# Attention group combine through a DRAM coefficient table, residual stream spilled to DRAM between the mixing and expert stages, and a second staging buffer for routing weights

A Trainium2 kernel in Tile, reviewed for correctness before it was run.

## The reference

~~~python
import math
import jax
import jax.numpy as jnp
from jax import lax
import numpy as np
D_MODEL = 1024
BATCH = 1
SEQ = 512
DEPTH = 1
EPS = 1e-6
NEG_INF = -1e30
DN_HEADS = 4
DN_DK = 128
DN_DV = 128
DN_KEY_W = DN_HEADS * DN_DK
DN_VAL_W = DN_HEADS * DN_DV
DN_CONV = 4
DN_CHUNK = 64
N_DIR = 2
DA_GROUPS = ((128, 1), (512, 4), (2048, 16))
DA_HEADS = 4
DA_HD = 128
DA_W = len(DA_GROUPS) * DA_HEADS * DA_HD
RP_BUCKETS = 32
RP_MAX_DIST = 1024
PEER_HEADS = 8
PEER_NKEYS = 128
PEER_QDIM = 256
PEER_TOPK = 16
PEER_EXPERTS = PEER_NKEYS * PEER_NKEYS
PEER_TOKEN_BLOCK = 128
IN_WIDTHS = (DN_KEY_W, DN_KEY_W, DN_VAL_W, DN_VAL_W, N_DIR * DN_HEADS, N_DIR * DN_HEADS,
             DA_W, DA_W, DA_W, D_MODEL, D_MODEL)
kernel_name = 'hybrid_deltanet_dilated_peer_encoder'
def rmsnorm(x, g):
    xf = x.astype(jnp.float32)
    y = xf * lax.rsqrt(jnp.mean(xf * xf, axis=-1, keepdims=True) + EPS)
    return (y * g.astype(jnp.float32)).astype(x.dtype)
def l2norm(x):
    return x * lax.rsqrt(jnp.sum(x * x, axis=-1, keepdims=True) + EPS)
def split_columns(t, widths):
    out, start = [], 0
    for w in widths:
        out.append(t[..., start:start + w])
        start += w
    return out
def centred_depthwise_conv(x, w):
    k, c = w.shape
    left = k // 2
    return lax.conv_general_dilated(x, w[:, None, :], window_strides=(1,), padding=[(left, k - 1 - left)],
                                    dimension_numbers=('NWC', 'WIO', 'NWC'), feature_group_count=c)
def gated_delta_rule(q, k, v, g, beta):
    r, s, dk = q.shape
    dv = v.shape[-1]
    c = DN_CHUNK
    n = s // c
    q = (q * (dk ** -0.5)).reshape(r, n, c, dk)
    k = k.reshape(r, n, c, dk)
    v = v.reshape(r, n, c, dv)
    beta = beta.reshape(r, n, c)
    gcum = jnp.cumsum(g.reshape(r, n, c), axis=-1)
    diff = gcum[..., :, None] - gcum[..., None, :]
    lower = jnp.tril(jnp.ones((c, c), dtype=bool))
    strict = jnp.tril(jnp.ones((c, c), dtype=bool), -1)
    decay = jnp.where(lower, jnp.exp(jnp.where(lower, diff, 0.0)), 0.0)
    kb = k * beta[..., None]
    lmat = jnp.where(strict, jnp.einsum('rnid,rnjd->rnij', kb, k) * decay, 0.0)
    amat = jnp.eye(c, dtype=jnp.float32) + lmat
    rhs = jnp.concatenate([v * beta[..., None], kb * jnp.exp(gcum)[..., None]], axis=-1)
    sol = lax.linalg.triangular_solve(amat, rhs, left_side=True, lower=True, unit_diagonal=True)
    u, w = sol[..., :dv], sol[..., dv:]
    intra = jnp.einsum('rnid,rnjd->rnij', q, k) * decay
    q_dec = q * jnp.exp(gcum)[..., None]
    k_dec = k * jnp.exp(gcum[..., -1:] - gcum)[..., None]
    g_last = jnp.exp(gcum[..., -1])
    def step(state, inp):
        u_i, w_i, intra_i, qd_i, kd_i, gl_i = inp
        v_new = u_i - jnp.einsum('rcd,rde->rce', w_i, state)
        out = jnp.einsum('rcd,rde->rce', qd_i, state) + jnp.einsum('rij,rje->rie', intra_i, v_new)
        state = state * gl_i[:, None, None] + jnp.einsum('rcd,rce->rde', kd_i, v_new)
        return state, out
    xs = tuple(jnp.moveaxis(a, 1, 0) for a in (u, w, intra, q_dec, k_dec, g_last))
    _, out = lax.scan(step, jnp.zeros((r, dk, dv), jnp.float32), xs)
    return jnp.moveaxis(out, 0, 1).reshape(r, s, dv)
def deltanet_branch(q, k, v, z, a, b, conv_w, a_log, dt_bias, out_norm):
    bsz, s, _ = q.shape
    f32 = jnp.float32
    qkv = jax.nn.silu(centred_depthwise_conv(jnp.concatenate([q, k, v], axis=-1), conv_w))
    q, k, v = split_columns(qkv, (DN_KEY_W, DN_KEY_W, DN_VAL_W))
    def heads(t, d):
        return t.reshape(bsz, s, DN_HEADS, d).transpose(0, 2, 1, 3).astype(f32)
    def per_dir(t):
        return t.reshape(bsz, s, N_DIR, DN_HEADS).transpose(2, 0, 3, 1).astype(f32)
    q, k, v = l2norm(heads(q, DN_DK)), l2norm(heads(k, DN_DK)), heads(v, DN_DV)
    g = -jnp.exp(a_log.astype(f32))[:, None, :, None] * jax.nn.softplus(per_dir(a) + dt_bias.astype(f32)[:, None, :, None])
    beta = jax.nn.sigmoid(per_dir(b))
    qs = jnp.stack([q, jnp.flip(q, 2)])
    ks = jnp.stack([k, jnp.flip(k, 2)])
    vs = jnp.stack([v, jnp.flip(v, 2)])
    gs = jnp.stack([g[0], jnp.flip(g[1], -1)])
    bs = jnp.stack([beta[0], jnp.flip(beta[1], -1)])
    rows = N_DIR * bsz * DN_HEADS
    o = gated_delta_rule(qs.reshape(rows, s, DN_DK), ks.reshape(rows, s, DN_DK), vs.reshape(rows, s, DN_DV),
                         gs.reshape(rows, s), bs.reshape(rows, s)).reshape(N_DIR, bsz, DN_HEADS, s, DN_DV)
    o = (o[0] + jnp.flip(o[1], 2)).transpose(0, 2, 1, 3)
    o = rmsnorm(o, out_norm) * jax.nn.silu(z.reshape(bsz, s, DN_HEADS, DN_DV).astype(f32))
    return o.reshape(bsz, s, DN_VAL_W)
def t5_bucket(rel):
    half = RP_BUCKETS // 2
    max_exact = half // 2
    n = np.abs(rel)
    large = max_exact + (np.log(np.maximum(n, 1) / max_exact) / math.log(RP_MAX_DIST / max_exact)
                         * (half - max_exact)).astype(np.int64)
    large = np.minimum(large, half - 1)
    return np.where(rel > 0, half, 0) + np.where(n < max_exact, n, large)
def dilated_group_attention(q, k, v, bias_table, window, dil):
    bsz, h, s, hd = q.shape
    side = window // (2 * dil)
    length = s // dil
    nb = -(-length // side)
    padded = nb * side
    def residue_blocks(t):
        t = t.reshape(bsz, h, length, dil, hd).transpose(0, 1, 3, 2, 4)
        t = jnp.pad(t, ((0, 0), (0, 0), (0, 0), (0, padded - length), (0, 0)))
        return t.reshape(bsz, h, dil, nb, side, hd)
    def with_neighbours(t):
        tp = jnp.pad(t, ((0, 0), (0, 0), (0, 0), (1, 1), (0, 0), (0, 0)))
        return jnp.concatenate([tp[:, :, :, :-2], tp[:, :, :, 1:-1], tp[:, :, :, 2:]], axis=4)
    qb = residue_blocks(q)
    kn = with_neighbours(residue_blocks(k))
    vn = with_neighbours(residue_blocks(v)).astype(jnp.float32)
    rel = np.arange(3 * side)[None, :] - side - np.arange(side)[:, None]
    key_idx = np.arange(nb)[:, None, None] * side + np.arange(3 * side)[None, None, :] - side
    valid = (np.abs(rel) <= side)[None] & (key_idx >= 0) & (key_idx < length)
    bias = bias_table.astype(jnp.float32)[:, t5_bucket(rel * dil)]
    scores = jnp.einsum('bhrnqd,bhrnkd->bhrnqk', qb, kn, preferred_element_type=jnp.float32) * (hd ** -0.5)
    scores = jnp.where(valid, scores + bias[None, :, None, None], NEG_INF)
    m = jnp.max(scores, axis=-1, keepdims=True)
    p = jnp.exp(scores - m)
    l = jnp.sum(p, axis=-1)
    o = jnp.einsum('bhrnqk,bhrnkd->bhrnqd', p, vn) / l[..., None]
    lse = m[..., 0] + jnp.log(l)
    o = o.reshape(bsz, h, dil, padded, hd)[:, :, :, :length].transpose(0, 1, 3, 2, 4).reshape(bsz, h, s, hd)
    lse = lse.reshape(bsz, h, dil, padded)[..., :length].transpose(0, 1, 3, 2).reshape(bsz, h, s)
    return o, lse
def dilated_attention_branch(q, k, v, rel_bias):
    bsz, s, _ = q.shape
    def groups(t):
        return t.reshape(bsz, s, len(DA_GROUPS), DA_HEADS, DA_HD).transpose(2, 0, 3, 1, 4)
    qg, kg, vg = groups(q), groups(k), groups(v)
    outs, lses = [], []
    for gi, (window, dil) in enumerate(DA_GROUPS):
        table = rel_bias[:, gi * DA_HEADS:(gi + 1) * DA_HEADS].T
        o, lse = dilated_group_attention(qg[gi], kg[gi], vg[gi], table, window, dil)
        outs.append(o)
        lses.append(lse)
    wts = jax.nn.softmax(jnp.stack(lses), axis=0)
    o = jnp.einsum('gbhs,gbhsd->bhsd', wts, jnp.stack(outs))
    return o.transpose(0, 2, 1, 3).reshape(bsz, s, DA_HEADS * DA_HD)
def peer_ffn(xn, w_q, sub_keys, expert_u, expert_v):
    bsz, s, d = xn.shape
    t = bsz * s
    x2 = xn.reshape(t, d)
    qh = (x2 @ w_q).reshape(t, PEER_HEADS, 2, PEER_QDIM // 2)
    scores = jnp.einsum('thcd,hckd->thck', qh, sub_keys, preferred_element_type=jnp.float32)
    sv, si = lax.top_k(scores, PEER_TOPK)
    cand = sv[..., 0, :, None] + sv[..., 1, None, :]
    cv, ci = lax.top_k(cand.reshape(t, PEER_HEADS, PEER_TOPK * PEER_TOPK), PEER_TOPK)
    i1 = jnp.take_along_axis(si[..., 0, :], ci // PEER_TOPK, axis=-1)
    i2 = jnp.take_along_axis(si[..., 1, :], ci % PEER_TOPK, axis=-1)
    experts = (i1 * PEER_NKEYS + i2).reshape(t, PEER_HEADS * PEER_TOPK)
    gates = jax.nn.softmax(cv, axis=-1).reshape(t, PEER_HEADS * PEER_TOPK)
    def token_block(args):
        xb, eb, gb = args
        act = jax.nn.gelu(jnp.einsum('tkd,td->tk', expert_u[eb], xb, preferred_element_type=jnp.float32))
        return jnp.einsum('tk,tkd->td', act * gb, expert_v[eb].astype(jnp.float32)).astype(xb.dtype)
    nblk = t // PEER_TOKEN_BLOCK
    out = lax.map(token_block, (x2.reshape(nblk, PEER_TOKEN_BLOCK, d),
                                experts.reshape(nblk, PEER_TOKEN_BLOCK, -1),
                                gates.reshape(nblk, PEER_TOKEN_BLOCK, -1)))
    return out.reshape(bsz, s, d)
def setup_inputs(seed: int = 0) -> dict:
    key = jax.random.key(seed)
    ks = jax.random.split(key, 18)
    f32 = jnp.float32
    def normal(k, shape, scale):
        return jax.random.normal(k, shape, f32) * scale
    dt = jnp.exp(jax.random.uniform(ks[5], (DEPTH, N_DIR, DN_HEADS), f32, math.log(1e-3), math.log(1e-1)))
    return {
        'x': normal(ks[0], (BATCH, SEQ, D_MODEL), 1.0),
        'norm_mix': 1.0 + normal(ks[1], (DEPTH, D_MODEL), 0.02),
        'w_in': normal(ks[2], (DEPTH, D_MODEL, sum(IN_WIDTHS)), D_MODEL ** -0.5),
        'dn_conv': normal(ks[3], (DEPTH, DN_CONV, 2 * DN_KEY_W + DN_VAL_W), DN_CONV ** -0.5),
        'dn_a_log': jnp.log(jax.random.uniform(ks[4], (DEPTH, N_DIR, DN_HEADS), f32, 1.0, 16.0)),
        'dn_dt_bias': dt + jnp.log(-jnp.expm1(-dt)),
        'dn_out_norm': 1.0 + normal(ks[6], (DEPTH, DN_DV), 0.02),
        'rel_bias': normal(ks[7], (RP_BUCKETS, len(DA_GROUPS) * DA_HEADS), 0.2),
        'w_branch_dn': normal(ks[8], (DEPTH, DN_VAL_W, D_MODEL), DN_VAL_W ** -0.5),
        'w_branch_da': normal(ks[9], (DEPTH, DA_HEADS * DA_HD, D_MODEL), (DA_HEADS * DA_HD) ** -0.5),
        'w_out': normal(ks[10], (DEPTH, D_MODEL, D_MODEL), D_MODEL ** -0.5),
        'norm_ffn': 1.0 + normal(ks[11], (DEPTH, D_MODEL), 0.02),
        'peer_wq': normal(ks[12], (DEPTH, D_MODEL, PEER_HEADS * PEER_QDIM), D_MODEL ** -0.5),
        'peer_sub_keys': normal(ks[13], (DEPTH, PEER_HEADS, 2, PEER_NKEYS, PEER_QDIM // 2), (PEER_QDIM // 2) ** -0.5),
        'peer_u': normal(ks[14], (DEPTH, PEER_EXPERTS, D_MODEL), D_MODEL ** -0.5),
        'peer_v': normal(ks[15], (DEPTH, PEER_EXPERTS, D_MODEL), PEER_HEADS ** -0.5),
        'norm_final': 1.0 + normal(ks[16], (D_MODEL,), 0.02),
    }
def reference(x, norm_mix, w_in, dn_conv, dn_a_log, dn_dt_bias, dn_out_norm, rel_bias, w_branch_dn,
              w_branch_da, w_out, norm_ffn, peer_wq, peer_sub_keys, peer_u, peer_v, norm_final):
    h = x
    for layer in range(DEPTH):
        xn = rmsnorm(h, norm_mix[layer])
        (dq, dk, dv, dz, da, db, aq, ak, av, gate_dn, gate_da) = split_columns(xn @ w_in[layer], IN_WIDTHS)
        o_dn = deltanet_branch(dq, dk, dv, dz, da, db, dn_conv[layer], dn_a_log[layer], dn_dt_bias[layer],
                               dn_out_norm[layer]).astype(h.dtype)
        o_da = dilated_attention_branch(aq, ak, av, rel_bias).astype(h.dtype)
        merged = (jax.nn.sigmoid(gate_dn) * (o_dn @ w_branch_dn[layer])
                  + jax.nn.sigmoid(gate_da) * (o_da @ w_branch_da[layer]))
        h = h + merged @ w_out[layer]
        h = h + peer_ffn(rmsnorm(h, norm_ffn[layer]), peer_wq[layer], peer_sub_keys[layer],
                         peer_u[layer], peer_v[layer])
    return rmsnorm(h, norm_final)
_drawn_inputs = setup_inputs
def setup_inputs(seed=0):
    import zlib
    import numpy as np
    out = dict(_drawn_inputs(seed))
    spreads = {}
    factors = {'dn_out_norm': 9.537, 'rel_bias': 11.329, 'norm_final': 23.364, 'norm_ffn': 8.916}
    for name, (base, spread) in spreads.items():
        noise = np.random.default_rng([zlib.crc32(name.encode()), seed]).standard_normal(out[name].shape)
        drawn = base * np.exp(spread * noise) if base else spread * noise
        out[name] = jnp.asarray(drawn.astype(out[name].dtype))
    for name, factor in factors.items():
        out[name] = (out[name] * factor).astype(out[name].dtype)
    return out
~~~

## The kernel before

This version passed the check below.

Parts that the change does not touch are left out, as marked.

~~~python
import math
from contextlib import ExitStack
import numpy as np
import concourse.bass as bass
import concourse.tile as tile
from concourse import mybir
F32 = mybir.dt.float32
F32R = mybir.dt.float32r
F16 = mybir.dt.float16
BF16 = mybir.dt.bfloat16
I32 = mybir.dt.int32
U32 = mybir.dt.uint32
AF = mybir.ActivationFunctionType
ALU = mybir.AluOpType
AX = mybir.AxisListType
PSUM = bass.MemoryType.PSUM
DRAM = bass.MemoryType.DRAM
P = 128
T = 512
NT = T // P
D = 1024
KD = D // P
EPS = 1e-6
NEG = -1e30
H = 4
DA = ((128, 1), (512, 4), (2048, 16))
REACH = (64, 64, 31)
WIDE = (384, 256, 256)
PH = 8
NCAND = 50
ROWS = (0, 16, 24, 29, 33, 36, 38, 40, 42)
TOPK = 16
RSQRT_MAGIC = float(0x5F3759DF)
_OFF = {"dq": 0, "dk": 512, "dv": 1024, "z": 1536, "ab": 2048, "aq": 2064, "ak": 3600, "av": 5136,
# ... lines 35 to 47 left out
BLOCKS = _blocks()
# ... lines 49 to 64 left out
def program(tc, a, out):
    nc = tc.nc
    V, S, G, PE = nc.vector, nc.scalar, nc.gpsimd, nc.tensor
    ctx = ExitStack()
    cpool = ctx.enter_context(tc.tile_pool(name="const", bufs=1))
    wpool = ctx.enter_context(tc.tile_pool(name="w", bufs=2))
    dram = ctx.enter_context(tc.tile_pool(name="dram", bufs=1, space=DRAM))
    ident = cpool.tile([P, P], F32, name="ident")
    iota = cpool.tile([P, P], F32, name="iota")
    csrc = a["consts"].rearrange("p (c x) -> p c x", c=6)
    nc.scalar.dma_start(ident, csrc[:, 0, :])
    def rsqrt(pool, dst, src, n, tag):
        t = pool.tile([P, n], F32, name="rt_" + tag, tag="rt_" + tag)
        V.tensor_scalar(dst.bitcast(I32), src.bitcast(I32), -0.5, RSQRT_MAGIC, op0=ALU.mult, op1=ALU.add)
        for _ in range(3):
            V.scalar_tensor_tensor(t, dst, -0.5, dst, op0=ALU.mult, op1=ALU.mult)
            V.tensor_tensor(t, t, src, op=ALU.mult)
            V.scalar_tensor_tensor(dst, t, 1.5, dst, op0=ALU.add, op1=ALU.mult)
    def split(hi, lo, src, scale=None, pin=False):
        if scale is None:
            S.copy(hi, src)
# ... lines 86 to 93 left out
    def wblock(src, shape, wpool=wpool, more=None, pin=False):
        wide = [P, 2048 + 128 * (wpool is w_pool)]
        hi = wpool.tile(wide, F32R, name="whi", tag="whi")
        lo = wpool.tile(wide, F32R, name="wlo", tag="wlo")
        if more is not None:
            hi, lo = (t.rearrange("p (k c) -> p k c", k=KD) for t in (hi, lo))
            split(hi[:, :, 256:], lo[:, :, 256:], more)
            for i in range(2):
                ks = slice(i * 4, (i + 1) * 4)
                raw = wpool.tile([P, 1024], F32, name="raw", tag="raw", bufs=3)
# ... lines 104 to 107 left out
        for i in range(2):
            part = slice(i * 1024, (i + 1) * 1024)
            raw = wpool.tile([P, 1024], F32, name="raw", tag="raw", bufs=3 if wpool is w_pool else 2)
# ... lines 111 to 127 left out
    def mean_square(pool, x, ms, bufs=2):
        sq = pool.tile(list(x.shape), F32, name="sq", tag="sq", bufs=bufs)
        S.activation(sq, x, AF.Square, scale=D ** -0.5, accum_out=ms)
    def inv_rms(pool, ms):
        n, parts = ms.shape[1:]
        tot = pool.tile([P, n], F32, name="tot", tag="tot")
        rs = pool.tile([P, n], F32, name="rs", tag="rs")
# ... lines 135 to 141 left out
    def norm_tile(psum, tag, rs, xin, xn, grow, hi, lo, n):
        tk = slice(n * P, (n + 1) * P)
        for k in range(0, KD, 4):
# ... lines 145 to 147 left out
            ps = psum.tile([P, 4, P], F32, name="psn", tag=tag, bufs=3)
# ... lines 149 to 152 left out
    with ExitStack() as mix:
        xp = mix.enter_context(tc.tile_pool(name="xT", bufs=1))
        psa = mix.enter_context(tc.tile_pool(name="psa", bufs=1, space=PSUM))
        xhi = xp.tile([P, KD, T], F32R, name="xhi")
        xlo = xp.tile([P, KD, T], F32R, name="xlo")
        ones = xp.tile([P, P], F32, name="ones")
        V.memset(ones, 1.0)
        warm = xp.tile([P, 1], F32, name="warm")
        S.activation(warm, ones[:, 0:1], AF.Square)
        cst = xp.tile([P, 4, P], F32, name="cst")
# ... lines 163 to 171 left out
        fill = mix.enter_context(tc.tile_pool(name="fill", bufs=2))
        bctx = ExitStack()
        bp = bctx.enter_context(tc.tile_pool(name="bias", bufs=1))
        g1 = bp.tile([1, D], F32, name="g1")
        rb = bp.tile([32, 12], F32, name="rb")
        oh = bp.tile([32, 321], F32, name="oh")
# ... lines 178 to 180 left out
        bias_d = [dram.tile([4, P, wd], F32, name=f"bias_d{g}") for g, wd in enumerate(WIDE)]
        lines = []
        for g in range(3):
            line = bp.tile([P, H, WIDE[g]], F32, name=f"line{g}")
            G.memset(line, NEG)
            lines.append(line)
        def bias_tables():
            col = 0
            for g in range(3):
# ... lines 190 to 192 left out
                for h0 in range(0, H, 2):
                    ps = psa.tile([P, 2, 256], F32, name="psb", tag="b", bufs=3)
# ... lines 195 to 199 left out
        with tc.tile_pool(name="x0", bufs=4) as x0p:
            grow = [psa.tile([P, 512], F32, name="growp", tag="mm", bufs=2) for _ in range(2)]
# ... lines 202 to 204 left out
            for n in range(NT):
                if n % 2 == 0:
                    mss.append(x0p.tile([P, 2, 2], F32, name="ms", tag="ms"))
                x0 = x0p.tile([P, D], F32, name="x0", tag="x0")
                x0s.append(x0)
                for i in range(2):
# ... lines 211 to 213 left out
                    if n == 1:
                        sq = x0p.tile([P, 512], F32, name="sqv", tag="sqv")
# ... lines 216 to 229 left out
            pdk = [psa.tile([P, T], F32, name="mmc", tag="b", bufs=3) for _ in range(2)]
# ... lines 231 to 235 left out
        def proj_c(w, j, tag="mm", bufs=2):
            ps = psa.tile([P, T], F32, name="mmc", tag=tag, bufs=bufs)
            mm3(ps, wcol(w, j), xhl, KD)
            return ps
        def proj_t(w, sel, rows, n=256):
            ps = psa.tile([P, n], F32, name="mmt", tag="mm", bufs=2)
# ... lines 242 to 245 left out
        d1 = dnctx.enter_context(tc.tile_pool(name="dn1", bufs=1, side="right"))
        oa = dnctx.enter_context(tc.tile_pool(name="oa", bufs=1, side="right")).tile([P, NT, H, P], F32, name="oa")
        convctx = ExitStack()
        dc = convctx.enter_context(tc.tile_pool(name="dnc", bufs=2, side="right"))
        cw = d1.tile([P, 12, 4], F32, name="cw")
        nc.scalar.dma_start(cw, a["dn_conv"].rearrange("p (c j) -> p c j", j=4))
        alog = d1.tile([P, 8], F32, name="alog")
        dtb = d1.tile([P, 8], F32, name="dtb")
        nc.scalar.dma_start(alog, a["dn_a_log"].to_broadcast([P, 8]))
        nc.scalar.dma_start(dtb, a["dn_dt_bias"].to_broadcast([P, 8]))
        wabr = d1.tile([P, KD, 16], F32, name="wabr")
        nc.scalar.dma_start(wabr, a["w_ab"].rearrange("p (k c) -> p k c", k=KD))
        ab = d1.tile([P, NT, 16], F32, name="ab")
        th_d = dram.tile([2, KD, P, T], F32, name="th_d")
        z_d = dram.tile([NT, P, T], F32, name="z_d")
        pa_d = dram.tile([KD, P, T], F32, name="pa_d")
        def z_block(b):
            w = next_block("z", wabr if b == 0 else None)
            for n in range(NT):
                ps = proj_t(w, lambda x: x[:, n * P:(n + 1) * P], P, 256 if b else 272)
                tt = fill.tile([P, T], F32, name="ft", tag="f")
# ... lines 267 to 272 left out
        qT = d1.tile([P, H, T], F32, name="qT")
        kT = d1.tile([P, H, T], F32, name="kT")
        kh = d1.tile([P, NT, H, P], F32, name="kh")
        vh = d1.tile([P, NT, H, P], F32, name="vh")
        osc = d1.tile([P, NT, H], F32, name="osc")
        ssk = d1.tile([P, H, NT], F32, name="ssk")
        ssq = d1.tile([P, H, NT], F32, name="ssq")
        rk = d1.tile([P, H, NT], F32, name="rk")
        rq = d1.tile([P, H, NT], F32, name="rq")
        def conv_silu(ps, c, dst=None):
            y = dc.tile([P, T], F32, name="y", tag="y")
# ... lines 284 to 287 left out
            th = dc.tile([P, T], F32, name="th", tag="th")
# ... lines 289 to 292 left out
        def to_tok(src):
            ps = psa.tile([P, NT, P], F32, name="ptok", tag="a", bufs=3)
# ... lines 295 to 297 left out
        for ty, nm in ((0, "dk"), (1, "dq"), (2, "dv")):
# ... lines 299 to 304 left out
            for pr in range(2):
                w = (wdk, wdk2)[pr] if ty == 0 else next_block(nm)
                for j in range(2):
# ... lines 308 to 319 left out
                    for n in range(NT):
                        junk = dc.tile([P, P], F32, name="junk", tag="junk")
                        S.activation(junk, pt_[:, n, :], AF.Square, accum_out=ss[:, h, n:n + 1])
                    if nm == "dk":
# ... lines 324 to 327 left out
                        pk = psa.tile([P, T], F32, name="pk", tag="a", bufs=3)
# ... lines 329 to 336 left out
        gg = d1.tile([P, NT, 8], F32, name="gg")
        be = d1.tile([P, NT, 8], F32, name="be")
        t8 = d1.tile([P, NT, 8], F32, name="t8")
# ... lines 340 to 351 left out
        gc = d1.tile([P, 2, NT, H], F32, name="gc")
        eg = d1.tile([P, 2, NT, H], F32, name="eg")
        neg = d1.tile([P, 2, NT, H], F32, name="neg")
        gl = d1.tile([P, 2, NT, H], F32, name="gl")
        kd = d1.tile([P, 2, NT, H], F32, name="kd")
        pg = psa.tile([P, 2, 2, NT, H], F32, name="pg", tag="a", bufs=3)
# ... lines 358 to 362 left out
        g_d = dram.tile([2, NT, H * P], F32, name="g_d")
        pgt = psa.tile([32, P], F32, name="pgt", tag="a", bufs=3)
        PE.transpose(pgt, gc.rearrange("p d n h -> p (d n h)"), ident)
        gt_ = d1.tile([32, P], F32, name="gt_")
# ... lines 367 to 375 left out
        m_d = dram.tile([2, NT, P, H * P], F32, name="m_d")
        i_d = dram.tile([2, NT, P, H * P], F32, name="i_d")
# ... lines 378 to 380 left out
        def bank(nm, tag):
            return psa.tile([P, H, P], F32, name=nm, tag=tag, bufs=3)
        b_d = dram.tile([2, 4, NT, H, 32, 32], F32, name="b_d")
        e_d = dram.tile([2, 4, NT, H, 32, 32], F32, name="e_d")
        diag = [slice(32 * b, 32 * b + 32) for b in range(4)]
        with tc.tile_pool(name="dn4", bufs=2, side="right") as d4:
            for n in (0, 3, 1, 2):
# ... lines 388 to 392 left out
                for d in range(2):
                    pgb = d4.tile([P, H, P], F32, name="pgb", tag="pgb")
                    nc.scalar.dma_start(f4(pgb), g_d[d, n:n + 1].to_broadcast([P, H * P]))
                    dt_ = d4.tile([P, H, P], F32, name="dt", tag="dt")
# ... lines 397 to 400 left out
                    mt = d4.tile([P, H, P], F32, name="mt", tag="mt")
                    it = d4.tile([P, H, P], F32, name="it", tag="it")
# ... lines 403 to 409 left out
                    if d == 0:
                        low = d4.tile([P, H, P], F32, name="mtt", tag="mtt")
# ... lines 412 to 414 left out
            lw = d4.tile([P, 32, 32], F32, name="lw", bufs=1)
            xw = d4.tile([P, 32, 32], F32, name="xw", bufs=1)
            tw = d4.tile([P, 16 * 17], F32, name="tw", bufs=1)
# ... lines 418 to 428 left out
        d3 = d2ctx.enter_context(tc.tile_pool(name="dn3", bufs=1, side="right"))
        st = d3.tile([P, 2, H, P], F32, name="state")
        zts = d3.tile([P, 2, H, P], F32, name="zts")
        G.memset(zts, 0.0)
        d2 = d2ctx.enter_context(tc.tile_pool(name="dn2", bufs=2, side="right"))
        onb = d1.tile([P, P], F32, name="onb")
        nc.scalar.dma_start(onb, a["dn_out_norm"].to_broadcast([P, P]))
        ss = d1.tile([P, NT, H], F32, name="ss")
        fs = d1.tile([P, NT, H], F32, name="fs")
        o2 = d1.tile([P, NT, H], F32, name="o2")
        V.tensor_tensor(o2, osc, osc, op=ALU.mult)
        def finish(n):
            z = d2.tile([P, H, P], F32, name="z", tag="z", bufs=1)
            nc.sync.dma_start(z, z_d[n].rearrange("p (h x) -> p h x", h=H))
            for h in range(H):
                junk = d2.tile([P, P], F32, name="junk", tag="ob1", bufs=1)
# ... lines 445 to 453 left out
        for s in range(NT):
            for d in range(2):
                n = (s, NT - 1 - s)[d]
                tk = slice(n * P, (n + 1) * P)
                xt = d2.tile([P, H, P], F32, name="xt", tag="xt")
                yt = d2.tile([P, H, P], F32, name="yt", tag="yt")
                mt = d2.tile([P, H, P], F32, name="mt", tag="mt")
                nc.sync.dma_start(f4(mt), m_d[d, n])
                it = d2.tile([P, H, P], F32, name="it", tag="it", bufs=1)
# ... lines 463 to 469 left out
                for wd in (32, 64):
# ... lines 471 to 475 left out
                    X, Y, Z = blocks(xt), blocks(yt), blocks(zt)
# ... lines 477 to 496 left out
                if s > 0:
# ... lines 498 to 500 left out
                    r_ = d2.tile([P, H, P], F32, name="r_", tag="r_", bufs=1)
# ... lines 502 to 507 left out
                vn = d2.tile([P, H, P], F32, name="vn", tag="vn")
# ... lines 509 to 513 left out
                if s < NT - 1:
                    vk = d2.tile([P, H, P], F32, name="vk", tag="vk", bufs=1)
# ... lines 516 to 532 left out
                if s == 1:
                    base = d2.tile([P, H, P], F32, name="ob1", tag="ob1", bufs=1)
# ... lines 535 to 541 left out
        def gates(which, nm):
            for b in range(4):
                w = next_block(nm)
                for j in range(2):
                    ps = proj_c(w, j)
                    t_ = fill.tile([P, T], F32, name="f", tag="f")
                    S.activation(t_, ps, AF.Tanh, scale=0.5)
                    nc.sync.dma_start(th_d[which, b * 2 + j], t_)
        def branch(src, hi, lo, use):
            for b in range(2):
                w = wblock(src[b], (4, 512))
                for i in range(4):
                    ps = psa.tile([P, T], F32, name="mmb", tag="mm", bufs=2)
# ... lines 555 to 557 left out
        def branch_a():
            d2ctx.close()
            with tc.tile_pool(name="oaT", bufs=1, side="right") as oap:
                def keep(i, ps):
                    t_ = oap.tile([P, T], F32, name="pa", tag="pa", bufs=4)
# ... lines 563 to 565 left out
                oahi = oap.tile([P, H, T], F32R, name="oahi")
                oalo = oap.tile([P, H, T], F32R, name="oalo")
# ... lines 568 to 576 left out
        if True:
            ap1 = mix.enter_context(tc.tile_pool(name="att1", bufs=1))
            ap2 = att.enter_context(tc.tile_pool(name="att2", bufs=2))
            og_d = dram.tile([12, P, T], F32, name="og_d")
            stat_d = dram.tile([T, 8], F32, name="stat_d")
            stats = []
            for g in range(3):
                dil = DA[g][1]
                wk = 256 if g == 0 else P
                stat = ap1.tile([P, NT, 8], F32, name=f"stat{g}")
# ... lines 587 to 590 left out
                for pr in range(2):
                    q = ap2.tile([P, 2, T], F32, name="q", tag="q")
                    k = ap2.tile([P, 2, T], F32, name="k", tag="k")
                    v = ap2.tile([P, 5, 256], F32, name="v", tag="v")
# ... lines 595 to 600 left out
                    for j in range(2):
                        cols = slice(j * P, (j + 1) * P)
                        ps = proj_c(w, j)
                        vT = ap2.tile([P, T], F32, name="vT", tag="vT", bufs=1)
                        S.copy(seen(vT), perm(ps))
                        pvt = psa.tile([P, NT, P], F32, name="pvt", tag="b", bufs=3)
                        if g == 0:
# ... lines 608 to 612 left out
                            pvl = psa.tile([64, P], F32, name="pvl", tag="b", bufs=3)
                            PE.transpose(pvl, vT[:, 448:], ident)
                            S.copy(v[:64, 4, cols], pvl)
                        else:
                            for n in range(NT):
                                PE.transpose(pvt[:, n, :], vT[:, n * P:(n + 1) * P], ident)
                            S.copy(v[:, :NT, cols], pvt)
                    for j in range(2):
                        h = pr * 2 + j
                        bt = ap2.tile([P, wk], F32, name="bt", tag="bt")
# ... lines 623 to 626 left out
                        st = ap2.tile([P, NT, wk], F32, name="st", tag="st", bufs=1)
                        pt_ = ap2.tile([P, NT, wk], F32, name="pt", tag="pt", bufs=1)
                        nm = ap2.tile([P, NT], F32, name="nm", tag="nm")
                        for n in range(NT):
# ... lines 631 to 634 left out
                            if n % 2 == 0:
                                ps = psa.tile([P, 2, 256], F32, name="pss", tag="b", bufs=3)
# ... lines 637 to 645 left out
                        po = psa.tile([P, T], F32, name="po", tag="b", bufs=3)
                        for n in range(NT):
                            halves = [(0, n, n), (1, n + 1, n)] if g == 0 else [(0, n, n)]
                            pp = psa.tile([P, 2, P], F32, name="pp", tag="b", bufs=3)
                            ptT = ap2.tile([P, 2, P], F32, name="ptT", tag="ptT", bufs=3)
                            for b, s, _ in halves:
                                cc0 = 64 if g == 0 and n == 0 and b == 0 else P * b
                                rows = 64 if g == 0 and (n, b) in ((0, 0), (3, 1)) else P
                                PE.transpose(pp[:rows, b, :], pt_[:, n, cc0:cc0 + rows], ident)
                                V.tensor_copy(ptT[:rows, b, :], pp[:rows, b, :])
                                PE.matmul(po[:, P * n:P * (n + 1)], v[:rows, s, j * P:(j + 1) * P],
                                          ptT[:rows, b, :], start=b == 0, stop=b == len(halves) - 1)
                        o_ = ap2.tile([P, T], F32, name="o_", tag="o_", bufs=1)
                        S.copy(perm(o_), seen(po))
                        nc.scalar.dma_start(og_d[g * 4 + h], o_)
                if g == 0:
                    nc.scalar.dma_start(stat_d.rearrange("(n p) e -> p n e", p=P), stat)
                    stat = ap1.tile([P, NT, 8], F32, name="stat0p")
# ... lines 664 to 668 left out
        mx = ap1.tile([P, NT, H], F32, name="mx")
        cg = ap1.tile([P, NT, 3, H], F32, name="cg")
        tl = ap1.tile([P, NT, 3, H], F32, name="tl")
# ... lines 672 to 683 left out
        hp = ctx.enter_context(tc.tile_pool(name="h", bufs=1, side="right"))
        obctx = ExitStack()
        obp = obctx.enter_context(tc.tile_pool(name="ob", bufs=1, side="right"))
        pc = psa.tile([12, NT, P], F32, name="pc", tag="b", bufs=3)
        for n in range(NT):
            PE.transpose(pc[:, n, :], cg[:, n].rearrange("p g h -> p (g h)"), ident)
        cthi = obp.tile([12, NT, P], F32R, name="cthi")
        ctlo = obp.tile([12, NT, P], F32R, name="ctlo")
        split(cthi, ctlo, pc)
        one = obp.tile([12, 12], F32R, name="one")
        S.copy(one, ident[:12, :12])
        obhi = obp.tile([P, H, T], F32R, name="obhi")
        oblo = obp.tile([P, H, T], F32R, name="oblo")
        cmb = obctx.enter_context(tc.tile_pool(name="cmb", bufs=6, side="right"))
        for h in range(H):
            for g in range(3):
                cb = psa.tile([P, NT, P], F32, name="cb", tag="b", bufs=3)
                c = g * 4 + h
                for i, t_ in enumerate((cthi, ctlo)):
                    PE.matmul(cb, one[:, c:c + 1].to_broadcast([12, P]), t_, start=i == 0, stop=i == 1)
                og = cmb.tile([P, T], F32, name="og", tag="og")
                nc.sync.dma_start(og, og_d[g * 4 + h])
                ogt = og.rearrange("p (l n) -> p n l", n=NT)
                V.tensor_tensor(ogt, ogt, cb, op=ALU.mult)
                if g:
                    V.tensor_tensor(o_, o_, og, op=ALU.add)
                else:
                    o_ = og
            split(obhi[:, h, :], oblo[:, h, :], o_)
        gates(1, "gb")
        mg = mix.enter_context(tc.tile_pool(name="mg", bufs=1))
        mhi = mg.tile([P, KD, T], F32R, name="mhi")
        mlo = mg.tile([P, KD, T], F32R, name="mlo")
        hs = hp.tile([P, NT, D], F32, name="hs")
        nc.sync.dma_start(hs, a["x"].rearrange("(n p) d -> p n d", p=P))
        with tc.tile_pool(name="mg2", bufs=3) as m2:
            def merge(i, ps):
                tb = m2.tile([P, T], F32, name="tb", tag="tb")
                pa = m2.tile([P, T], F32, name="pa", tag="pa")
# ... lines 723 to 725 left out
                V.tensor_tensor(tb, tb, pa, op=ALU.add)
                split(mhi[:, i, :], mlo[:, i, :], tb, 0.5)
            branch(a["w_branch_da"], obhi, oblo, merge)
        obctx.close()
        x2p = ctx.enter_context(tc.tile_pool(name="x2", bufs=1, side="right"))
        x2hi = x2p.tile([P, KD, T], F32R, name="x2hi")
        x2lo = x2p.tile([P, KD, T], F32R, name="x2lo")
        x2g = x2p.tile([P, D], F32, name="x2g")
        gacc = x2p.tile([P, D], F32, name="gacc")
        qh0 = gacc.rearrange("p (j t) -> p j t", j=2)
        x2hl = lambda k: (x2hi[:, k, :], x2lo[:, k, :])
        np_ = mix.enter_context(tc.tile_pool(name="nrm", bufs=2))
        grow = np_.tile([P, D], F32, name="grow2", bufs=1)
        nc.scalar.dma_start(grow, a["norm_ffn"].to_broadcast([P, D]))
        ms = np_.tile([P, NT, 4], F32, name="ms", bufs=1)
        for e in range(4):
            w = wblock(a["w_out"][e], (KD, 256))
            for n in range(NT):
                tk = slice(n * P, (n + 1) * P)
                ps = psa.tile([P, 256], F32, name="mmo", tag="mm", bufs=2)
                mm3(ps, lambda k: (mhi[:, k, tk], mlo[:, k, tk]), lambda k: (w[0][:, k, :], w[1][:, k, :]), KD, by_k=True)
                part = hs[:, n, e * 256:(e + 1) * 256]
                V.tensor_tensor(part, part, ps, op=ALU.add)
                mean_square(np_, part, ms[:, n, e:e + 1])
                if e == 3 and n == 2:
                    wq0 = wblock(a["peer_wq"][0], (KD, 256))
                    pq = [psa.tile([P, T], F32, name="psq", tag="a", bufs=3) for _ in range(2)]
                    half_proj(wq0, pq, x2hl, 0)
                if e == 3:
                    xn = x2g if n == NT - 1 else np_.tile([P, D], F32, name="xn", tag="xn")
                    norm_tile(psa, "b", inv_rms(np_, ms[:, n:n + 1, :]), hs[:, n, :], xn, grow, x2hi, x2lo, n)
        half_proj(wq0, pq, x2hl, 1)
        for j in range(2):
            S.copy(qh0[:, j, :], pq[j])
    TD = 3 * P
    with ExitStack() as peer:
        x2dl = lambda k: (x2hi[:, k, :TD], x2lo[:, k, :TD])
        NB = 64
        ge_d = dram.tile([NB, P, 2, TD], F32, name="ge_d")
        w_d = dram.tile([12, P, P, 32], F32, name="w_d")
        GS = 2.0 ** 15
        AHEAD = 2
        NF = 36
        gp = peer.enter_context(tc.tile_pool(name="gather", bufs=4))
        gact = gp.tile([P, P], F32, name="gact", bufs=1)
        ggate = gp.tile([P, P], F32, name="ggate", bufs=1)
        gidx = gp.tile([P, P], I32, name="gidx", bufs=1)
        def gather(rows, slot):
            t_ = gp.tile([P, D], F32, name="grow", tag="grow")
            G.indirect_dma_start(out=t_, out_offset=None, in_=rows,
                                 in_offset=bass.IndirectOffsetOnAxis(ap=gidx[:, slot:slot + 1], axis=0))
            return t_
        def gathered():
            LAG = 3
            waiting = []
            def use(part, s, t_):
                if part == 0:
                    tc.keep_in_program_order(V.scalar_tensor_tensor(
                        t_, t_, 1.0, x2g, op0=ALU.mult, op1=ALU.mult, accum_out=gact[:, s:s + 1]))
                    return
                if s == 0:
                    S.activation(gact, gact, AF.Gelu_apprx_tanh)
                    V.tensor_tensor(gact, gact, ggate, op=ALU.mult)
                    V.tensor_scalar(gacc, t_, gact[:, 0:1], None, op0=ALU.mult)
                else:
                    tc.keep_in_program_order(V.scalar_tensor_tensor(
                        gacc, t_, gact[:, s:s + 1], gacc, op0=ALU.mult, op1=ALU.add))
            for part, rows in enumerate((a["peer_u_rows"], a["peer_v_rows"])):
                for s in range(P):
                    waiting.append((part, s, gather(rows, s)))
                    if len(waiting) > LAG:
                        use(*waiting.pop(0))
# ... lines 798 to 807 left out
        psu = peer.enter_context(tc.tile_pool(name="psu", bufs=2, space=PSUM))
        gep = peer.enter_context(tc.tile_pool(name="ge", bufs=AHEAD + 2))
        KEEP = 3
        gek = peer.enter_context(tc.tile_pool(name="gek", bufs=KEEP)) if KEEP else None
        def layer1(b, w=None):
            w = w or wblock(a["peer_u"][b], (2, KD, P))
            ge = (gek if NF - KEEP <= b < NF else gep).tile([P, 2, TD], F32, name="ge", tag="ge")
            for j in range(2):
                ps = psu.tile([P, T], F32, name="psu", tag="u")
# ... lines 817 to 819 left out
        with ExitStack() as rt:
            psb = rt.enter_context(tc.tile_pool(name="psb", bufs=1, space=PSUM))
            rp = rt.enter_context(tc.tile_pool(name="rt", bufs=1))
            def top16(pool, src, val, idx, n):
                rest = pool.tile([P, n], F32, name="rest", tag="rest")
# ... lines 825 to 832 left out
            iotab = rp.tile([P, P], BF16, name="iotab")
            V.tensor_copy(iotab, iota)
            iota16 = iotab[:, :TOPK]
            iota2 = rp.tile([P, P, 2], F16, name="iota2")
            V.tensor_copy(iota2, iota.unsqueeze(2).to_broadcast([P, P, 2]))
            sv = rp.tile([P, NT, 16, TOPK], F32, name="sv")
            si = rp.tile([P, NT, 16, TOPK], U32, name="si")
            with tc.tile_pool(name="wq", bufs=2) as wq:
                late16 = []
                for b in range(8):
                    w = wblock(a["peer_wq"][b], (KD, 256)) if b else wq0
                    sk = wq.tile([P, 2, P], F32, name="sk", tag="sk")
                    nc.scalar.dma_start(sk, a["sub_keys"][:, b * 256:(b + 1) * 256].rearrange("p (c k) -> p c k", c=2))
                    qh = wq.tile([P, 2, T], F32, name="qh", tag="qh") if b else qh0
                    for j in range(2):
                        if b:
                            ps = psu.tile([P, T], F32, name="psq", tag="u")
                            mm3(ps, wcol(w, j), x2hl, KD)
                            S.copy(qh[:, j, :], ps)
                        ps = psb.tile([P, NT, P], F32, name="pssc", tag="s", bufs=2)
                        sc4 = wq.tile([P, NT, P], F32, name="sc4", tag="sc4")
# ... lines 854 to 861 left out
            up = rt.enter_context(tc.tile_pool(name="up", bufs=2))
            def route(n, gate, keys):
                sif = rp.tile([P, 16, TOPK], BF16, name="sif", tag="sif")
                V.tensor_copy(sif, si[:, n])
                cv = rp.tile([P, PH, TOPK], F32, name="cv", tag="cv")
                ci = rp.tile([P, PH, TOPK], U32, name="ci", tag="ci")
                cand = up.tile([P, PH, NCAND], F32, name="cand", tag="cand", bufs=1)
                s1, s2 = (sv[:, n].rearrange("p (h c) k -> p h c k", c=2)[:, :, c, :] for c in range(2))
                for a_ in range(8):
                    m_ = TOPK // (a_ + 1)
                    V.tensor_tensor(cand[:, :, ROWS[a_]:ROWS[a_] + m_], s2[:, :, :m_],
                                    s1[:, :, a_:a_ + 1].to_broadcast([P, PH, m_]), op=ALU.add)
                V.tensor_tensor(cand[:, :, ROWS[8]:], s1[:, :, 8:], s2[:, :, 0:1].to_broadcast([P, PH, 8]), op=ALU.add)
                yield
                for h in range(PH):
                    top16(up, cand[:, h, :], cv[:, h, :], ci[:, h, :], NCAND)
                    if h % 4 == 3:
                        yield
                pf = rp.tile([P, P], F16, name="pf", tag="pf")
                code = rp.tile([P, P], F16, name="code", tag="code")
                term = rp.tile([P, P], F16, name="term", tag="term")
                fl = lambda t_: t_.rearrange("p h k -> p (h k)")
                V.tensor_copy(pf, fl(ci))
                V.tensor_scalar(code, pf, float(1 - ROWS[8]), 0.0, op0=ALU.add, op1=ALU.max)
# ... lines 886 to 892 left out
                codei = rp.tile([P, P], I32, name="codei", tag="codei")
                V.tensor_copy(codei, code)
                gs = rp.tile([P, PH], F32, name="gs", tag="gs")
                V.tensor_tensor(gate, cv, cv[:, :, 0:1].to_broadcast([P, PH, TOPK]), op=ALU.subtract)
                S.activation(gate, gate, AF.Exp)
                V.reduce_sum(gs, gate, axis=AX.X)
                V.reciprocal(gs, gs)
                V.tensor_tensor(gate, gate, gs.unsqueeze(2).to_broadcast([P, PH, TOPK]), op=ALU.mult)
                for half in range(2):
                    pos = rp.tile([P, P], I32, name="pos", tag="pos")
                    posf = rp.tile([P, P, 2], BF16, name="posf", tag="posf")
                    if half == 0:
                        V.tensor_scalar(pos, codei, 15, None, op0=ALU.bitwise_and)
                        V.tensor_copy(posf, pos.unsqueeze(2).to_broadcast([P, P, 2]))
                    else:
                        V.tensor_scalar(pos, codei, 4, None, op0=ALU.logical_shift_right)
                        V.tensor_tensor(posf, pf.unsqueeze(2).to_broadcast([P, P, 2]),
                                        pos.unsqueeze(2).to_broadcast([P, P, 2]), op=ALU.subtract)
                    for h in range(0, PH, 4):
                        eq = up.tile([P, 4, TOPK, TOPK], BF16, name="eq", tag="eq")
                        V.tensor_tensor(eq.rearrange("p h k (a b) -> p (h k) a b", b=2),
                                        posf[:, h * TOPK:(h + 4) * TOPK].unsqueeze(2).to_broadcast([P, 64, 8, 2]),
                                        iota16.rearrange("p (a b) -> p a b", b=2).unsqueeze(1)
                                        .to_broadcast([P, 64, 8, 2]), op=ALU.is_equal)
                        tab = sif.rearrange("p (h c) k -> p h c k", c=2)[:, h:h + 4, half:half + 1, :]
                        V.tensor_tensor(eq, eq, tab.to_broadcast([P, 4, TOPK, TOPK]), op=ALU.mult)
                        for m_ in (8, 4, 2):
                            V.tensor_tensor(eq[..., :m_], eq[..., :m_], eq[..., m_:2 * m_], op=ALU.add)
                        V.tensor_tensor(keys[half][:, h:h + 4], eq[..., 0], eq[..., 1], op=ALU.add)
                        yield
            hk = lambda t_: t_.rearrange("p (h k) -> p h k", h=PH)
            def routing():
                for n in (0, NT - 1, 1, 2):
                    k1 = rp.tile([P, P], F32, name="k1", tag="k1t")
                    k2 = rp.tile([P, P], F32, name="k2", tag="k2t")
                    gt = ggate if n == NT - 1 else rp.tile([P, P], F32, name="gt", tag="gtt")
# ... lines 929 to 934 left out
                    tT = up.tile([P, 4, P], F16, name="tT", tag="tT")
                    for i, t_ in enumerate((k1, k2, gt)):
                        ps = psb.tile([P, P], F32, name="pst", tag="s", bufs=2)
                        PE.transpose(ps, t_, ident)
                        S.activation(tT[:, i, :], ps, AF.Copy, scale=1.0 if i < 2 else GS)
                    V.scalar_tensor_tensor(tT[:, 3, :], ps, GS, tT[:, 2, :], op0=ALU.mult, op1=ALU.subtract)
                    i4 = iota2.unsqueeze(1).to_broadcast([P, 4, P, 2])
                    for tg in range(4):
                        stage = up.tile([P, P, 32], F32, name="stage", tag="stage", bufs=1)
                        for t8 in range(4):
                            t0 = tg * 32 + t8 * 8
                            by4 = lambda i: (tT[:, i, t0:t0 + 8].rearrange("p (a b) -> p a b", b=2)
                                             .unsqueeze(2).to_broadcast([P, 4, P, 2]))
                            e1 = up.tile([P, 4, P, 2], F16, name="e1", tag="e1")
                            e2 = up.tile([P, 4, P, 2], F16, name="e2", tag="e2")
# ... lines 950 to 952 left out
                            for i in range(2):
                                o = up.tile([P, 4, P, 2], F16, name="eg", tag=f"eg{i}")
                                V.tensor_tensor(o, e2, by4(2 + i), op=ALU.mult)
                                ge_.append(o)
                            for t4 in range(0, 8, 4):
                                ps = psb.tile([P, 4, P], F32, name="psw", tag="w", bufs=2)
                                for t in range(4):
                                    pair, one = divmod(t4 + t, 2)
                                    for i in range(2):
                                        PE.matmul(ps[:, t, :], e1[:, pair, :, one], ge_[i][:, pair, :, one],
                                                  start=i == 0, stop=i == 1)
                                ts_ = t8 * 8 + t4
                                S.activation(stage[:, :, ts_:ts_ + 4].rearrange("p i t -> p t i"), ps, AF.Copy, scale=1.0 / GS)
                            if t8 % 2:
                                yield
                        nc.scalar.dma_start(w_d[n * 4 + tg], stage)
            steps = routing()
            kept = {}
            ready = False
            for b in range(NF):
                ge = layer1(b, None if b else first)
                if b < NF - KEEP:
                    nc.sync.dma_start(ge_d[b], ge)
                else:
                    kept[b] = ge
# ... lines 978 to 983 left out
        with ExitStack() as vv:
            psc = vv.enter_context(tc.tile_pool(name="psc", bufs=1, space=PSUM))
            vp = vv.enter_context(tc.tile_pool(name="vp", bufs=2))
            w2pool = vv.enter_context(tc.tile_pool(name="w2", bufs=2))
            acc = [[psc.tile([P, 512], F32, name=f"acc{n}{e}") for e in range(2)] for n in range(NT - 1)]
            gfin = x2g
            def final(n, delta):
                ms = vp.tile([P, 1, 2], F32, name="ms", tag="ms")
                for e in range(2):
                    part = hs[:, n, e * 512:(e + 1) * 512]
                    V.tensor_tensor(part, part, delta[e], op=ALU.add)
                    mean_square(vp, part, ms[:, 0, e:e + 1], 1)
                rs = inv_rms(vp, ms)
                for e in range(2):
                    cols = slice(e * 512, (e + 1) * 512)
                    V.scalar_tensor_tensor(hs[:, n, cols], hs[:, n, cols], rs, gfin[:, cols], op0=ALU.mult, op1=ALU.mult)
                    (nc.sync, nc.scalar)[e].dma_start(out[n * P:(n + 1) * P, cols], hs[:, n, cols])
# ... lines 1001 to 1003 left out
            for b in order:
# ... lines 1005 to 1009 left out
                else:
                    ge = gep.tile([P, 2, TD], F32, name="ge", tag="ge")
                    nc.sync.dma_start(ge, ge_d[b])
                if b % 2 == 0:
                    wt = vp.tile([P, 12, 4, 32], F32, name="wt", tag="wt")
                    nc.sync.dma_start(wt, w_d[:, :, 2 * b:2 * b + 4, :].rearrange("g p j t -> p g j t"))
                hhi = vp.tile([P, 2, TD], F32R, name="hhi", tag="hhi")
                hlo = vp.tile([P, 2, TD], F32R, name="hlo", tag="hlo")
                g4 = ge.rearrange("p j (g t) -> p j g t", g=12)
                j0 = 2 * (b % 2)
                V.tensor_tensor(g4, g4, wt[:, :, j0:j0 + 2, :].rearrange("p g j t -> p j g t"), op=ALU.mult)
                split(hhi, hlo, ge)
                if b == order[-1]:
                    for _ in gsteps:
                        pass
                    nc.sync.dma_start(gfin, a["norm_final"].to_broadcast([P, D]))
                    final(NT - 1, [gacc[:, e * 512:(e + 1) * 512] for e in range(2)])
                todo = [(j, n, x, y, e) for j in range(2) for n in range(NT - 1)
                        for x, y in ((hhi, vhi), (hhi, vlo), (hlo, vhi)) for e in range(2)]
                if b == order[-1]:
                    todo.sort(key=lambda q: (q[1], q[4]))
                for i, (j, n, x, y, e) in enumerate(todo):
                    PE.matmul(acc[n][e], x[:, j, n * P:(n + 1) * P], y[:, j, e * 512:(e + 1) * 512],
                              start=b == order[0] and j == 0 and x is hhi and y is vhi,
# ... lines 1034 to 1036 left out
                pace(5 if b >= NF else 2)
    ctx.close()
def layout(n):
    c = np.ascontiguousarray
    w = n["w_in"][0].reshape(KD, P, -1)
    w_in = np.stack([w[:, :, o:o + 256].transpose(1, 0, 2).reshape(P, 2048) for _, o in BLOCKS])
    consts, oh = _consts()
    def wcols(x, k, cols):
        return c(x.reshape(k, P, -1, cols).transpose(2, 1, 0, 3).reshape(-1, P, k * cols))
    return {
        "x": c(n["x"][0]), "norm_mix": c(n["norm_mix"][0].reshape(1, D)), "w_in": c(w_in),
# ... lines 1048 to 1061 left out
def kernel(**inputs):
# ... lines 1063 to 1066 left out
    a = {k: nc.dram_tensor(k, v.shape, mybir.dt.from_np(v.dtype), kind="ExternalInput").ap() for k, v in arrays.items()}
    out = nc.dram_tensor("out", (T, D), F32, kind="ExternalOutput").ap()
# ... lines 1069 to 1073 left out
~~~

## The change

The change replaces the per-head PE broadcast of the dilated-attention combine weights with one small table in DRAM that is read back as a partition broadcast, already in token order. It stops keeping the residual `hs` in SBUF for the whole expert stage: each token tile goes to `hs_d` once it is complete and `final` reloads it. The 16 KiB per partition that this frees during routing pays for a second `stage` buffer, so that writing `w_d` can overlap with filling the next block.

~~~diff
--- before.py
+++ after.py
@@ -680,32 +680,28 @@
         V.tensor_tensor(mx, mx, tl[:, :, 2, :], op=ALU.add)
         V.reciprocal(mx, mx)
         for g in range(3):
             V.tensor_tensor(cg[:, :, g, :], cg[:, :, g, :], mx, op=ALU.mult)
-        hp = ctx.enter_context(tc.tile_pool(name="h", bufs=1, side="right"))
         obctx = ExitStack()
         obp = obctx.enter_context(tc.tile_pool(name="ob", bufs=1, side="right"))
         pc = psa.tile([12, NT, P], F32, name="pc", tag="b", bufs=3)
         for n in range(NT):
             PE.transpose(pc[:, n, :], cg[:, n].rearrange("p g h -> p (g h)"), ident)
-        cthi = obp.tile([12, NT, P], F32R, name="cthi")
-        ctlo = obp.tile([12, NT, P], F32R, name="ctlo")
-        split(cthi, ctlo, pc)
-        one = obp.tile([12, 12], F32R, name="one")
-        S.copy(one, ident[:12, :12])
+        c_d = dram.tile([12, T], F32, name="c_d")
+        ct = obp.tile([12, T], F32, name="ct")
+        S.copy(ct.rearrange("c (l n) -> c n l", n=NT), pc)
+        nc.sync.dma_start(c_d, ct)
         obhi = obp.tile([P, H, T], F32R, name="obhi")
         oblo = obp.tile([P, H, T], F32R, name="oblo")
         cmb = obctx.enter_context(tc.tile_pool(name="cmb", bufs=6, side="right"))
         for h in range(H):
             for g in range(3):
-                cb = psa.tile([P, NT, P], F32, name="cb", tag="b", bufs=3)
                 c = g * 4 + h
-                for i, t_ in enumerate((cthi, ctlo)):
-                    PE.matmul(cb, one[:, c:c + 1].to_broadcast([12, P]), t_, start=i == 0, stop=i == 1)
+                cb = cmb.tile([P, T], F32, name="cb", tag="cb", bufs=4)
+                nc.sync.dma_start(cb, c_d[c:c + 1].to_broadcast([P, T]))
                 og = cmb.tile([P, T], F32, name="og", tag="og")
                 nc.sync.dma_start(og, og_d[g * 4 + h])
-                ogt = og.rearrange("p (l n) -> p n l", n=NT)
-                V.tensor_tensor(ogt, ogt, cb, op=ALU.mult)
+                V.tensor_tensor(og, og, cb, op=ALU.mult)
                 if g:
                     V.tensor_tensor(o_, o_, og, op=ALU.add)
                 else:
                     o_ = og
@@ -713,9 +709,10 @@
         gates(1, "gb")
         mg = mix.enter_context(tc.tile_pool(name="mg", bufs=1))
         mhi = mg.tile([P, KD, T], F32R, name="mhi")
         mlo = mg.tile([P, KD, T], F32R, name="mlo")
-        hs = hp.tile([P, NT, D], F32, name="hs")
+        hs = mg.tile([P, NT, D], F32, name="hs")
+        hs_d = dram.tile([NT, P, D], F32, name="hs_d")
         nc.sync.dma_start(hs, a["x"].rearrange("(n p) d -> p n d", p=P))
         with tc.tile_pool(name="mg2", bufs=3) as m2:
             def merge(i, ps):
                 tb = m2.tile([P, T], F32, name="tb", tag="tb")
@@ -751,8 +748,9 @@
                     wq0 = wblock(a["peer_wq"][0], (KD, 256))
                     pq = [psa.tile([P, T], F32, name="psq", tag="a", bufs=3) for _ in range(2)]
                     half_proj(wq0, pq, x2hl, 0)
                 if e == 3:
+                    nc.scalar.dma_start(hs_d[n], hs[:, n, :])
                     xn = x2g if n == NT - 1 else np_.tile([P, D], F32, name="xn", tag="xn")
                     norm_tile(psa, "b", inv_rms(np_, ms[:, n:n + 1, :]), hs[:, n, :], xn, grow, x2hi, x2lo, n)
         half_proj(wq0, pq, x2hl, 1)
         for j in range(2):
@@ -939,9 +937,9 @@
                         S.activation(tT[:, i, :], ps, AF.Copy, scale=1.0 if i < 2 else GS)
                     V.scalar_tensor_tensor(tT[:, 3, :], ps, GS, tT[:, 2, :], op0=ALU.mult, op1=ALU.subtract)
                     i4 = iota2.unsqueeze(1).to_broadcast([P, 4, P, 2])
                     for tg in range(4):
-                        stage = up.tile([P, P, 32], F32, name="stage", tag="stage", bufs=1)
+                        stage = up.tile([P, P, 32], F32, name="stage", tag="stage", bufs=2)
                         for t8 in range(4):
                             t0 = tg * 32 + t8 * 8
                             by4 = lambda i: (tT[:, i, t0:t0 + 8].rearrange("p (a b) -> p a b", b=2)
                                              .unsqueeze(2).to_broadcast([P, 4, P, 2]))
@@ -988,17 +986,19 @@
             acc = [[psc.tile([P, 512], F32, name=f"acc{n}{e}") for e in range(2)] for n in range(NT - 1)]
             gfin = x2g
             def final(n, delta):
                 ms = vp.tile([P, 1, 2], F32, name="ms", tag="ms")
+                hs = vp.tile([P, D], F32, name="hs", tag="hs")
+                nc.scalar.dma_start(hs, hs_d[n])
                 for e in range(2):
-                    part = hs[:, n, e * 512:(e + 1) * 512]
+                    part = hs[:, e * 512:(e + 1) * 512]
                     V.tensor_tensor(part, part, delta[e], op=ALU.add)
                     mean_square(vp, part, ms[:, 0, e:e + 1], 1)
                 rs = inv_rms(vp, ms)
                 for e in range(2):
                     cols = slice(e * 512, (e + 1) * 512)
-                    V.scalar_tensor_tensor(hs[:, n, cols], hs[:, n, cols], rs, gfin[:, cols], op0=ALU.mult, op1=ALU.mult)
-                    (nc.sync, nc.scalar)[e].dma_start(out[n * P:(n + 1) * P, cols], hs[:, n, cols])
+                    V.scalar_tensor_tensor(hs[:, cols], hs[:, cols], rs, gfin[:, cols], op0=ALU.mult, op1=ALU.mult)
+                    (nc.sync, nc.scalar)[e].dma_start(out[n * P:(n + 1) * P, cols], hs[:, cols])
             order = list(range(NF, NB)) + list(range(NF))
             new = dict(kept)
             new.update({b: layer1(b) for b in range(NF, NF + AHEAD)})
             for b in order:
~~~

## The check

The check is the build for the chip, then a run in the instruction-level simulator with its race detector on. The run must end, and the outputs must be finite and agree with the reference within bounds. The ways it can end:

A. it passes
B. a data race: two accesses to the same memory (SBUF, PSUM or DRAM) that nothing orders, a PSUM bank conflict among them
C. a semaphore race: a wait that different increments can meet, or an increment or clear that is not ordered with a wait and can change what the wait sees
D. deadlock or hang: instructions wait on each other for ever, whether the build finds the cycle, the simulator stops, or the run times out
E. NaN or inf turns up in an output or on the way
F. wrong values: finite, but they differ from the reference by more than the check allows
G. a read of memory that was never written or still holds another tile's data, or an access out of bounds
H. the build refuses the kernel: no space, an operand or instruction that the hardware rules do not allow, or a check of the builder such as low-precision accumulation
I. the chip stops the program with an error

## The review, before the run

**Combine layout, the riskiest arithmetic.** `pc[c, n, l]` holds the transposed coefficients. The old code multiplied it against `og.rearrange("p (l n) -> p n l", n=NT)`, so token t = 4l + n. The new copy `S.copy(ct.rearrange("c (l n) -> c n l", n=NT), pc)` puts `pc[c, n, l]` at `ct[c, 4l + n]`, which is the same token order. With n in 0..3 and l in 0..127 it fills all 512 columns of all 12 rows, so `c_d` is fully written. Row `c = g * 4 + h` matches the `"p g h -> p (g h)"` transpose and the old selector `one[:, c:c+1]`. The plain `og * cb` is therefore correct. The coefficient stays fp32 instead of passing through a two-term F32R split, so precision does not fall.

**Order through `c_d`.** There is one writer, `nc.sync.dma_start(c_d, ct)`, and there are 12 readers, `c_d[c:c + 1].to_broadcast([P, T])`. It is a tracked pool tile. The existing `g_d[d, n:n + 1].to_broadcast([P, H * P])` has the same form and passed. The shape is [1, 512] to [128, 512].

**Slots in `cmb`.** `cb` has 4 buffers and each is free after a single multiply. `og` keeps 6. One head holds at most three `og` tiles, with `o_` aliasing the first. Both tags are allocated in the order of use, so no slot cycle forms.

**PSUM.** Tag "b" loses the `cb` tiles and keeps `pc`, which is 2 KiB and one bank. The tag counts a=3, b=3, mm=2 still make eight banks.

**Residual spill.** `hs[:, n, :]` gets its last quarter at `e == 3`. The store `nc.scalar.dma_start(hs_d[n], hs[:, n, :])` comes after that add. No shown line writes `hs` after it. `norm_tile` takes the tile as `xin`, and the old version needed that tile intact as the residual afterwards. All four n are stored, so `hs_d` has no unwritten part. The release of `mg` waits for the tracked store.

**Reload.** Inside `final`, `hs` becomes a local [P, D] tile and every index there drops n. `delta[e]`, `gfin[:, cols]` and the output slices are all [128, 512]. Four calls share two slots. A third load waits for the output DMAs of the first call, and those do not depend on the third. The shown expert-stage code uses the old `hs` nowhere else.

**Space.**
- Routing: minus 16 KiB for `hs` (4·1024·4 bytes), plus 16 KiB for the second `stage` (128·32·4). The sum is unchanged.
- Output stage: minus 16 KiB, plus 8 KiB for the two reload tiles.
- `mg` and norm stage: `hs` only moves from the right side to the left, so the total is unchanged.
- Lifetime of `obctx`: `cb` adds 8 KiB and `ct` adds 2 KiB, while `cthi` and `ctlo` remove 4 KiB. The net is about +6 KiB.

The last item is the only growth. The live set there is roughly `w` 46, `xT` 35, `fill` 4, `mg` 48, `mg2` 12, `obp` 18 and `cmb` 20, plus small tables, or about 185 to 190 KiB. The Trainium skill's page "SBUF — State Buffer" gives about 208 KiB usable. This assumes that the `att` and `bias` pools are closed by then. For `att2`, at about 43 KiB, the old version would not have fitted otherwise.

**Stage buffer.** Every `stage` tile gets 32 token columns, 8 fills of 4, before its DMA. A second slot only relaxes the reuse wait.

**Engine rules.** DMA never touches PSUM here: the table goes PSUM, ScalarE, SBUF, DRAM. The new DVE multiply has both SBUF inputs starting at partition 0. No new low-precision accumulation appears.

The place that deserves the least trust is the SBUF total while `obctx` and `mg` are both open, because it is estimated partly from pools whose closing lines are not shown.

Chances: A 87%, B 3%, C 1%, D 2%, E 0.5%, F 2%, G 1%, H 3%, I 0.5%.

Forecast: A

## The result

The version passed the check. It also gave the right result on a Trainium2 chip.

## Which parts matter

Each of these was run through the same check:

- the change without its part at lines 684 to 684 (from `hp = ctx.enter_context(tc.tile_pool(name="h", bufs=1, side="right"))`) of the kernel before: passed the check
- the change without its part at lines 992 to 1000 (from `for e in range(2):`) of the kernel before: deadlocked ("DeadlockException: Deadlock detected! / Tile psq_6347 (needed by I-6348, InstMatmult from kernel.py::121) is waiting for a slot of tag 'u' of pool 'psu' (bufs=2); all of that tag's slots are held by psq_6220, psq_6277. / Tile whi_6588 (needed by I-6592, InstTensorCopy from kernel.py::85) is waiting for a slot of tag 'whi' (without tag= or offset=, a tile's tag is its name) of pool 'w' (bufs=2); all of that tag's slots are held by whi_6334, whi_6461.")

## Why

**The moved residual is the part that bears load.** Before the change, `hs` lived in `hp`, opened on `ctx`, which closes at the end of `program`. Now `hs = mg.tile([P, NT, D], F32, name="hs")` belongs to a pool on `mix`, which closes before `with ExitStack() as peer:`. No printed line after `mix` touches that tile. `final` makes its own `hs = vp.tile([P, D], F32, name="hs", tag="hs")` and loads `hs_d[n]`.

The second partial run shows what the reload is for. With `final` left as it was, it again uses the `mg` tile at the very end of the program, and the build deadlocked.

In code order, the report reads as follows. `psq_6220` and `psq_6277` come first, then `whi_6334`, `psq_6347`, `whi_6461` and `whi_6588`. The `psq` tiles of tag 'u' come from the `peer_wq` loop, two per trip after the first. `psq_6347` lies 127 after `psq_6220`, the same step as between the three `whi` tiles, which fits consecutive trips of that loop. Which trips they are is not settled.

`psq_6347` waits for the slots of the two earlier `psq` tiles, and `whi_6588` for those of the two earlier `whi` tiles. `whi_6334` and `psq_6347` then belong to one trip, so the `whi` wait follows from the `psq` wait. The `whi` block of the trip before is no longer a holder. The step still owed on the two held `psq` tiles is then most likely `S.copy(qh[:, j, :], ps)`; matmuls that read only `wlo` are not excluded by this.

Why that copy cannot run is not printed. The likely reason is that a routing tile needs space still held by `hs`, whose release waits for `final`, which comes after routing. The report does not name `hs`, so this link is an inference.

**The spill is complete and final.** `nc.scalar.dma_start(hs_d[n], hs[:, n, :])` stands under `e == 3`, after the last quarter is added, for every `n`. Placed before that add, it would have saved a stale last quarter and given finite wrong values (not run). Store and reload both use the scalar queue. The queue is not what orders them; the dependency that Tile tracks on `hs_d` is.

**The combine keeps token order.** `og` holds token 4l + n at column 4l + n, and `S.copy(ct.rearrange("c (l n) -> c n l", n=NT), pc)` puts that token's coefficient at the same column of `ct`. A straight copy would have paired coefficients with the wrong tokens and given finite wrong values (not run). One store fills all 12 rows of `c_d` before the 12 broadcast reads, again ordered by the tracked tile.

**Slots.** Each `cb` is free after one multiply. In `final`, a `vp` slot comes free once the two output DMAs of an earlier call have read it.

**Space.** The full change built, so the allocation fits. How close it comes to the limit is not shown.

**The `hp` line.** Keeping it also passed. The pool then holds no tile, so deleting it is only tidying.

No run isolates the `c_d` path or the second `stage` buffer.

## On a chip

This version also gave the right result on a Trainium2 chip, so for that run little stays open. What remains is timing: the Trainium skill's page "DMA: Bandwidth & Descriptors" says that sharing a queue does not make a DMA see what an earlier DMA wrote, so both round trips, `c_d` and `hs_d`, rest on completion waits. The race detector raised no complaint about them, and one chip run gave the right result, which is consistent with their being present; nothing shown measures whether the change is faster.

## The review in hindsight

The forecast was right. The step that decided it was following `hs` across its new lifetime: the store comes after the last add, `final` shadows the name with a local tile, and "The shown expert-stage code uses the old `hs` nowhere else." The partial run that deadlocked shows that this was the condition to close. The token-order arithmetic for `ct` also stands.

There is one flaw of weight. The review treated the pool change mainly as a question of bytes and named the SBUF total as the place of least trust. It did not say that moving `hs` from a pool on `ctx` to one on `mix` can turn a later use into a build deadlock, although `mg = mix.enter_context(...)` and the old `hs` reads in `final` show the hazard without a run. Deadlock was weighed mostly through slot counts of `cmb` and `vp`.

The space estimate itself reached the right side, with the assumption about closed pools stated openly.

## What to carry to other kernels

When a tile moves to a pool that closes earlier, list every later use of that tile and check that each was redirected. Here, leaving the last stage on the old tile ended in a build deadlock whose report named slots of other pools and not that tile. When data goes out to DRAM and back, check that the store follows the last write and that something other than the shared DMA queue orders the reload.
